# A change to a kernel

A Trainium2 kernel in raw Bass. Each change is traced through the code before it is run; then its result is given, and at the end why.

## The inputs

From the reference program:

~~~python
D_MODEL = 1024
BATCH = 1
SEQ = 1024
DEPTH = 2
PLE_DIM = 256
MIX_WIDTH = D_MODEL
N_EVEN = (DEPTH + 1) // 2
N_ODD = DEPTH // 2
DEEPNORM_ALPHA = (2.0 * DEPTH) ** 0.25
DEEPNORM_BETA = (8.0 * DEPTH) ** -0.25
LN_EPS = 1e-5
RMS_EPS = 1e-6
DN_HEADS = 4
DN_DK = 128
DN_DV = 128
DN_WIDTH = DN_HEADS * DN_DV
DN_QKV = 2 * DN_HEADS * DN_DK + DN_WIDTH
DN_AB = 4 * DN_HEADS
DN_CONV = 5
DN_CHUNK = 64
RK_HEADS = 8
RK_HEAD = 64
RK_WIDTH = RK_HEADS * RK_HEAD
RK_DECAY_LORA = 64
RK_ICLR_LORA = 64
RK_SHIFT = 3 * RK_WIDTH + 2 * RK_DECAY_LORA + RK_ICLR_LORA
RK_GN_EPS = 64e-5
EVEN_SPLITS = [DN_QKV, DN_QKV + DN_AB, DN_QKV + DN_AB + DN_WIDTH, DN_QKV + DN_AB + DN_WIDTH + RK_SHIFT]
EVEN_IN = DN_QKV + DN_AB + DN_WIDTH + RK_SHIFT + RK_WIDTH
RK_SPLITS = [RK_WIDTH, 2 * RK_WIDTH, 3 * RK_WIDTH, 3 * RK_WIDTH + RK_DECAY_LORA, 3 * RK_WIDTH + 2 * RK_DECAY_LORA]
HY_WIDTH = MIX_WIDTH
HY_ORDER = 2
HY_SHORT = 3
HY_EMB = 33
HY_FILTER_WIDTH = 64
HY_TARGET = 1e-2
def setup_inputs(seed=0):
    out = dict(first_inputs(seed))
    for name, value in second_inputs(seed + 1).items():
        if name != "x":
            out[name + "_2"] = value
    return out
def setup_inputs(seed=0):
    import zlib
    import numpy as np
    out = dict(_drawn_inputs(seed))
    spreads = {}
    factors = {'dn_norm': 8.0,
     'rk_w2': 8.0,
     'rk_a0': 8.0,
     'rk_a2': 2.967,
     'rk_k_k': 8.0,
     'rk_k_a': 8.0,
     'rk_r_k': 4.063,
     'rk_ln_w': 8.0,
     'rk_ln_b': 8.0,
     'hy_conv_b': 8.0,
     'hy_ffn_w1': 5.451,
     'hy_ffn_b1': 8.0,
     'hy_ffn_w2': 5.875,
     'hy_ffn_b2': 8.0,
     'hy_ffn_w3': 5.767,
     'hy_ffn_b3': 8.0,
     'hy_ffn_freq': 8.0,
     'hy_ffn_out': 5.511,
     'hy_deltas': 8.0,
     'ple_norm': 4.399,
     'ada_b_2': 3.422,
     'norm1_gain_2': 8.0,
     'mla_q_a_gain_2': 8.0,
     'mla_w_q_b_2': 3.943,
     'mla_kv_a_gain_2': 8.0,
     'mla_q_gain_2': 8.0,
     'mla_k_gain_2': 8.0,
     'nsa_q_gain_2': 8.0,
     'nsa_kc_gain_2': 8.0,
     'nsa_ks_gain_2': 8.0,
     'nsa_kw_gain_2': 8.0,
     'cmp_pos_k_2': 8.0,
     'cmp_w1_k_2': 5.369,
     'cmp_w2_k_2': 5.106,
     'cmp_pos_v_2': 8.0,
     'norm2_gain_2': 8.0}
    for name, (base, spread) in spreads.items():
        noise = np.random.default_rng([zlib.crc32(name.encode()), seed]).standard_normal(out[name].shape)
        drawn = base * np.exp(spread * noise) if base else spread * noise
        out[name] = jnp.asarray(drawn.astype(out[name].dtype))
    for name, factor in factors.items():
        out[name] = (out[name] * factor).astype(out[name].dtype)
    return out
~~~

## The kernel

This version passes the check below. Parts that the changes do not touch are left out, as marked.

~~~python
from contextlib import ExitStack
import numpy as np
import concourse.bass as bass
from concourse import mybir
F32 = mybir.dt.float32
I32 = mybir.dt.int32
F32R = mybir.dt.float32r
BF16 = mybir.dt.bfloat16
ALU = mybir.AluOpType
ACT = mybir.ActivationFunctionType
AX = mybir.AxisListType
ds = bass.ds
T = 1024
D = 1024
P = 128
H2 = 512
# ... lines 17 to 30 left out
    def sb(self, name, shape, dt=F32):
        return self.ctx.enter_context(self.nc.sbuf_tensor(f"{self.tag}_{name}", shape, dt))
# ... lines 33 to 36 left out
    def ps(self, name, shape, dt=F32):
        return self.ctx.enter_context(self.nc.psum_tensor(f"{self.tag}_{name}", shape, dt))
    def sem(self, name):
        self.sems.append(self.nc.alloc_semaphore(name=f"{self.tag}_{name}"))
        return self.sems[-1]
    def sem2(self, name):
        return [self.sem(f"{name}{u}") for u in range(2)]
# ... lines 44 to 66 left out
    def __init__(self, eng, sem, base=0):
        self.eng, self.sem, self.base, self.n = eng, sem, base, 0
# ... lines 69 to 98 left out
        raw, hi, lo = (t[:, u, :, :].rearrange("p k m -> p (k m)") for t in (self.raw, self.hi, self.lo))
# ... lines 100 to 111 left out
def rows(ap, r, n=P):
    return ap[ds(r, n), :]
# ... lines 114 to 131 left out
        self.a, self.dst, self.lo, self.count = a, dst, lo, hi - lo
        self.part = 0 if lo == 0 else 1
        self.c, self.silu_c, self.b, self.g, self.one = (st.sb("mod_" + n, [P, m]) for n, m in (
            ("c", 8), ("silu", 8), ("bias", 48), ("gains", 16), ("one", 1)))
# ... lines 136 to 138 left out
        self.ps = st.ps("mod_ps", [P, H2])
        self.const_in, self.one_set, self.silu_done, self.w_in, self.added, self.prod, self.vec, self.stored = (
            st.sem("mod_" + n) for n in ("const_in", "one_set", "silu_done", "w_in", "added", "prod", "vec", "stored"))
# ... lines 142 to 152 left out
        for lo, n in ((self.lo, self.count), (48 + 8 * self.part, 8)):
# ... lines 154 to 193 left out
        self.a, self.consts, self.dst = a, c, dst
        self.pi = st.sb("rope_int", [P, T], I32)
        self.pf, self.n, self.z = (st.sb("rope_" + x, [P, T]) for x in ("pos", "n", "z"))
        self.cols = st.sb("rope_cols", [P, 4, 3])
        self.const_in, self.vec, self.done, self.stored, self.float_pos = (
            st.sem("rope_" + x) for x in ("const_in", "vec", "done", "stored", "float_pos"))
# ... lines 200 to 218 left out
        for part in (PI_1, PI_2, PI_3):
# ... lines 220 to 265 left out
def linear(nc, tag, srcs, kt, wt, nt, dst, kind="copy", side=(), side_row=(0, 0), col=None, width=T,
           alpha=1.0, beside=None, split=True, unroll=False):
# ... lines 268 to 290 left out
        scale = st.sb("scale", [P, nt]) if col is not None else None
        ps = st.ps("ps", [P, 2, halves, H2])
        src_in, col_in = [st.sem(f"src_in{k}") for k in range(0 if kept_in else kt)], st.sem("col_in")
        side_in, prod, func, mid_done, out_ready, stored = (
            st.sem2(n) for n in ("side_in", "prod", "func", "mid_done", "out_ready", "stored"))
# ... lines 296 to 448 left out
def norm(nc, tag, src, kt, dst, scale, bias, eps, average, centre=False, gains=None):
# ... lines 450 to 464 left out
        const_in, mean_done, centred, squared, sq_used, root, inv, scaled = (
            st.sem(n) for n in ("const_in", "mean_done", "centred", "squared", "sq_used", "root", "inv", "scaled"))
        x_in = [st.sem(f"x_in{k}") for k in range(0 if kept_in else kt)]
        out_ready, stored, upper_done, lower_done = (
            st.sem(n) for n in ("out_ready", "stored", "upper_done", "lower_done"))
# ... lines 470 to 541 left out
def linear_conv(nc, tag, x, wt, nt, taps, w, dst, bias=False, silu=False, l2=None, shift=False,
                beside=None, fill=None):
    pad = taps // 2
    cols = taps + (1 if bias else 0)
# ... lines 546 to 559 left out
            ps = st.ps("ps", [P, 2, 2, H2])
        pp = st.ps("product", [P, 2, 2, H2])
        const_in, edges, mid_w = (st.sem(n) for n in ("const_in", "edges", "mid_w"))
        prod, pre_in, tap, silu_done, squared, summed, plus_eps, root, inv, out_ready, stored = (
            st.sem2(n) for n in ("prod", "pre_in", "tap", "silu_done", "squared", "summed", "plus_eps", "root",
                                 "inv", "out_ready", "stored"))
        last = os if l2 else (y if silu else acc)
# ... lines 567 to 728 left out
def delta_net(nc, tag, qkv, ab, a_log, dt_bias, consts, dst):
    NCH = T // P
    LV = 6
# ... lines 732 to 734 left out
        ident, tri, cap = st.sb("ident", [P, P]), st.sb("tri", [P, 2, P]), st.sb("cap", [P, 2, P])
        ident64, masks = st.sb("ident64", [P, RH]), st.sb("masks", [P, 2, LV, RH])
# ... lines 737 to 742 left out
        first = [st.ps(f"first{d}", [P, NH, P]) for d in range(2)]
        second = [st.ps(f"second{d}", [P, NH, P]) for d in range(2)]
        const_in, gate, gate_act, gate_t, zeroed = (
            st.sem(n) for n in ("const_in", "gate", "gate_act", "gate_t", "zeroed"))
# ... lines 747 to 755 left out
        at, x, xt, ys = ([st.sb(f"{n}{d}", [P, NH, RH]) for d in range(2)] for n in ("at", "x", "xt", "ys"))
# ... lines 757 to 759 left out
        last = [P - 1, 0]
# ... lines 761 to 924 left out
                    dve.tensor_tensor(turns[d][c % 2]["pt"][:, :, :], first[d][:, :, :], b["dt"][:, :, :], ALU.mult).then_inc(s["pt"], 1)
                def values(d, c):
                    s = per[d]
                    dve.wait_ge(s["v_turned"], c + 1)
                    dve.tensor_tensor(turns[d][c % 2]["vb"][:, :, :], first[d][:, :, :], bl4(beta_of(d, c)),
                                      ALU.mult).then_inc(s["v_scaled"], 1)
# ... lines 931 to 1266 left out
RH = 64
RPAIRS = 4
RCH = T // RH
def front(nc, tag, x, fill, wt, a, c, qkv, s_rk, gates, decayed, shared, last_decay):
    C = float(np.exp(-0.5))
    HT = H2
    NB, HB = T // P, HT // P
    groups = (("s1", "g0", "s5"), ("q0", "g1", "q1"), ("s2", "s6", "g2", "s8"), ("q2", "g3", "q3"),
              ("s3", "s7", "g4", "s9"), ("q4", "g5", "q5"), ("s10", "g6", "s11", "v0"), ("q6", "g7", "q7"), ("v1", "v2", "v3"))
    NU = 8
# ... lines 1277 to 1279 left out
    kind = [k for k, _ in order]
    source = [{"q": 0, "v": 8, "s": 12, "g": 26}[k] + i for k, i in order]
    at = {t: n for n, t in enumerate(order)}
# ... lines 1283 to 1295 left out
    with Stage(nc, tag) as st:
# ... lines 1297 to 1301 left out
        scales, fix, ident = st.sb("scales", [P, 8]), st.sb("fix", [P, 2]), st.sb("ident", [P, P])
        eps, ones, head_ones = fix[:, 0:1], fix[:, 1:2], st.sb("head_ones", [P, 2])
        l2r, l2i = st.sb("l2r", [P, NB]), st.sb("l2i", [P, NB])
        cw = st.sb("cols", [P, RPAIRS, 5])
# ... lines 1306 to 1316 left out
        spread, unit_spread_ps, unit, sums = (st.ps("spread", [P, HB, P]), st.ps("unit_spread", [P, HB, P]), st.ps("unit", [P, HB, P]),
                                              st.ps("sums", [P, H2]))
        w_in = st.sem2("w_in")
        x_in = [st.sem(f"x_in{k}") for k in range(8)]
        taps_in, const_in, fixed, edges, mid_w, w_upper, w_lower, upper_x, lower_x, prod, taken, tap = (
            st.sem(n) for n in ("taps_in", "const_in", "fixed", "edges", "mid_w", "w_upper", "w_lower", "upper_x", "lower_x",
                                "prod", "taken", "tap"))
# ... lines 1324 to 1328 left out
        scaled, projected, gated, sqd, summed, root, inv, spread_done, normed, scanned, expd, made, last_taken = (
            st.sem(n) for n in ("scaled", "projected", "gated", "sqd", "summed", "root", "inv", "spread_done", "normed", "scanned",
                                "expd", "made", "last_taken"))
        ring_left, k2_left = [st.sem(f"ring_left{n}") for n in range(5)], st.sem("k2_left")
        flat = lambda t: t.rearrange("p h t -> p (h t)")
        chunks = lambda t: t.rearrange("p (c t) -> p c t", t=RH)
        HC = HT // RH
# ... lines 1336 to 1731 left out
def rwkv(nc, tag, decayed, shared, last_decay, consts, early, yk, early_in, prefetch):
    LV = 6
# ... lines 1734 to 1737 left out
        ident, masks = st.sb("ident", [P, RH]), st.sb("masks", [P, 2, LV, RH])
        strict, incl = st.sb("strict", [P, 2, RH]), st.sb("incl", [P, 2, RH])
        banks = [[st.ps(f"bank{n}{d}", [P, 2 * RPAIRS, RH]) for n in "aydg"] for d in range(2)]
        const_in, state_zeroed = st.sem("const_in"), st.sem("state_zeroed")
# ... lines 1742 to 1750 left out
        first, second = slice(0, RPAIRS), slice(RPAIRS, 2 * RPAIRS)
# ... lines 1752 to 2001 left out
def mixer_outputs(nc, tag, mix, early, yk, early_in, early_count, gates, shared, c, dn_cols, rk_cols):
    order = ("d0", "d1", "r0", "d2", "r1", "d3", "r2", "r3")
    NT, NB = len(order), T // P
    rk = [m[0] == "r" for m in order]
    tile = [int(m[1]) for m in order]
    before = [sum(rk[:j]) for j in range(NT + 1)]
# ... lines 2008 to 2012 left out
        ident, ones64, centre, one = (st.sb(n, [P, P]) for n in ("ident", "ones64", "centre", "one"))
        dn_w, rk_w, eps = st.sb("dn_w", [P, 4, 3]), st.sb("rk_w", [P, 4, 3]), st.sb("eps", [P, 2])
        root, inv = st.sb("root", [P, 2, 2 * NB]), st.sb("inv", [P, 2, 2 * NB])
# ... lines 2016 to 2223 left out
def hyena_project(nc, tag, x, fill, wt, w, dst, a, c, pm, inv_norm):
    NT, TAPS, HW = 24, 3, 64
    NU, PER_Q, FIRST = 32, 8, 6
# ... lines 2227 to 2474 left out
CLASSES = (0, 2, 1, 3)
# ... lines 2476 to 2826 left out
ROPE_THETA = 500000.0
QB = T // P
NCMP = 63
SCALE_M, SCALE_N = 96 ** -0.5, 64 ** -0.5
# ... lines 2831 to 2854 left out
def projections(nc, tag, hn, a, c, mod, rope, outs):
    SLOTS = prep_slots()
# ... lines 2857 to 2876 left out
    MB, MOD_LO, MOD_N = 2, 16, 32
# ... lines 2878 to 3025 left out
                def beside(s, k):
                    if k == 3 and s >= 1 and s - 1 in sums:
                        sum_squares(s - 1)
                    if s in SPREADS and k in (2, 6):
                        spread_out(SPREADS[s][k // 4])
                    if s in TURNED and k == 5:
                        turn_tokens(TURNED[s])
                    if s == 12 and k == 6:
                        pe.wait_ge(pb_used, user["mod"])
                        pe.wait_ge(added, 8 * MOD_N // MB)
                        for n in range(MOD_N):
                            mm = pe.matmul(pb[:, 0, n:n + 1], acc[:, n, :], one[:, :], start=True, stop=True)
                        mm.then_inc(pb_done, 1)
# ... lines 3039 to 3330 left out
def nsa_attention(nc, tag, qn, ksw, vs, vw, sel, pct, vc, gates, c, dst):
# ... lines 3332 to 3356 left out
    with Stage(nc, tag) as st:
# ... lines 3358 to 3384 left out
        with nc.Block(no_gpsimd_drain=True) as block:
            @block.gpsimd
            def _(pool):
# ... lines 3388 to 3391 left out
                for g in range(2):
                    for x, src in enumerate((vs, vw)):
                        values = src.rearrange("(b p) c -> p b c", p=P)[:, :, g * 64:g * 64 + 64]
# ... lines 3395 to 3416 left out
            def _(pe):
# ... lines 3418 to 3425 left out
                def scores(x):
# ... lines 3427 to 3431 left out
                    masked = [(at, 0 if j == b else 1) for at, (kind, j) in enumerate(blocks)
# ... lines 3433 to 3444 left out
                def turn_maxima(u):
                    take(m_copied, u + 1)
                    pe.wait_ge(m_ready, u + 1)
                    for r in range(4):
                        mm = pe.matmul(ps[0:32, 0, r * P:(r + 1) * P], mq[:, u % 2, r, :], identb[:, :], start=True, stop=True)
                    mm.then_inc(m_turned, 1)
                def turned_scores(s):
                    u, i, _, step = flat[s]
                    g, b, _, _, _ = units[u]
                    pe.wait_ge(expd, max(s - 1, 0))
                    for n, (x, j) in enumerate(step):
                        lo = 64 * n
                        pe.matmul(pst[:, 2 * (s % 2) + n, :].rearrange("p (r t) -> p r t", t=P),
                                  k[g][x][lo:lo + 64, j * P:(j + 1) * P], q[g][lo:lo + 64, :, b * P:(b + 1) * P],
                                  start=True, stop=False)
                    for n, (x, j) in enumerate(step):
                        mask = 0 if j == b else 1 if x == 1 and j == b - 2 else None
                        if mask is not None:
                            pe.matmul(pst[:, 2 * (s % 2) + n, :], identb[:, :],
                                      maskt[:, mask, :, :].rearrange("p r t -> p (r t)"), start=False, stop=False)
                    pe.wait_ge(m_copied, u + 1)
                    for n, (x, j) in enumerate(step):
                        mm = pe.matmul(pst[:, 2 * (s % 2) + n, :], rowb[:, j if x == 0 else 8, :], mt[:, u % 2, :],
                                       start=False, stop=True)
                    mm.then_inc(st_done, 1)
                def values(s):
                    u, i, _, step = flat[s]
                    g, b, w0, _, _ = units[u]
                    pe.wait_ge(v_in[g], 32)
                    pe.wait_ge(expd, s + 1)
                    for n, (x, j) in enumerate(step):
                        first, last = j == (0, w0)[x], j == b
                        if first:
                            pe.wait_ge((sel_read, win_read)[x], u)
                        for r in range(4):
                            mm = pe.matmul(sums(x)[:, r, :], pt[:, s % 3, n, r * P:(r + 1) * P], v[x][:, j, g, :],
                                           start=(first and r == 0), stop=(last and r == 3))
                    mm.then_inc(pv_done, 1)
# ... lines 3483 to 3500 left out
                for s in range(NS + 2):
                    if s < NS:
                        u, i, last, _ = flat[s]
# ... lines 3504 to 3517 left out
            def _(dve):
                def reduce(x):
                    u, p, blocks, last = x
                    g, b, w0, _, _ = units[u]
                    dve.wait_ge(scored, chunk_no(x) + 1)
                    pieces = segments(blocks)
                    for n, (kind, at, j, count) in enumerate(pieces):
                        src = ps[:, :, at * P:(at + count) * P]
                        if kind == 0:
                            op = dve.tensor_reduce(bm[:, 2 * p:2 * p + 2, 2 * j:2 * (j + count)],
                                                   src.rearrange("p h (n t) -> p h n t", t=64), AX.X, ALU.max)
                        else:
                            op = dve.tensor_reduce(wm[:, 2 * p:2 * p + 2, j - w0:j - w0 + count],
                                                   src.rearrange("p h (n t) -> p h n t", t=P), AX.X, ALU.max)
                    op.then_inc(reduced, 1)
                    if last:
                        row_maxima(u, chunk_no(x) + 1)
                def row_maxima(u, chunks):
                    g, b, w0, _, _ = units[u]
                    nb, nw, y = 2 * b + 2, b - w0 + 1, mq[:, u % 2, :, :]
                    lists = sl[:, g, b, 0:nb].unsqueeze(1).to_broadcast([P, 4, nb])
                    part = lambda n: y[:, :, 16 + n:20 + n:3].rearrange("p r k -> p k r")
# ... lines 3540 to 3554 left out
                def normalise(u, x, s):
                    g, b, _, _, _ = units[u]
                    n = 2 * u + x
                    gate = gt[:, b, 12 * g + 1 + x:12 * g + 12:3].unsqueeze(2)
                    dve.wait_ge(pv_done, s + 1)
                    dve.reciprocal(rs[:, x, :].unsqueeze(2), sums(x)[:, :, 64:65]).then_inc(inv, 1)
                    dve.wait_ge(inv, n + 1)
                    dve.tensor_tensor(rs[:, x, :].unsqueeze(2), rs[:, x, :].unsqueeze(2), gate, ALU.mult).then_inc(gated, 1)
                    dve.wait_ge(gated, n + 1)
                    factor = rs[:, x, :].unsqueeze(2).to_broadcast([P, 4, 64])
                    if x == 0:
                        dve.wait_ge(f_turned, max(u - 1, 0))
                        dve.tensor_tensor(comb[:, u % 2, :, :], sums(0)[:, :, 0:64], factor, ALU.mult).then_inc(sel_read, 1)
                    else:
                        dve.tensor_tensor(wpart[:, :, :], sums(1)[:, :, 0:64], factor, ALU.mult).then_inc(win_read, 1)
                        dve.wait_ge(win_read, u + 1)
                        dve.wait_ge(sel_read, u + 1)
                        dve.tensor_tensor(comb[:, u % 2, :, :], comb[:, u % 2, :, :], wpart[:, :, :],
                                          ALU.add).then_inc(summed, 1)
# ... lines 3574 to 3585 left out
                for s in range(NS + 1):
# ... lines 3587 to 3589 left out
                    for u in range(NU):
                        if s >= 1 and sel_step[u] == s - 1:
                            normalise(u, 0, s - 1)
                        if s >= 1 and last_step[u] == s - 1:
                            normalise(u, 1, s - 1)
                    if s < NS:
                        for x in ahead[s][1]:
                            reduce(x)
            @block.scalar
            def _(act):
                def copy_maxima(u):
                    act.wait_ge(m_turned, u + 1)
                    if u >= 2:
                        act.wait_ge(st_done, last_step[u - 2] + 1)
                    act.activation(mt[:, u % 2, :], ps[0:32, 0, :], ACT.Copy).then_inc(m_copied, 1)
                def copy_back(u):
                    g, b, _, _, _ = units[u]
                    act.wait_ge(f_turned, u + 1)
                    act.activation(ob[g][:, :, b * P:(b + 1) * P], ps[:, 0, 0:2 * P].rearrange("p (h t) -> p h t", t=P),
                                   ACT.Copy).then_inc(f_copied, 1)
                copy_maxima(0)
                for s in range(NS + 2):
                    if s < NS:
                        u, i, last, step = flat[s]
                        act.wait_ge(st_done, s + 1)
                        act.wait_ge(pv_done, max(s - 2, 0))
                        act.activation(pt[:, s % 3, 0:len(step), :], pst[:, 2 * (s % 2):2 * (s % 2) + len(step), :], ACT.Exp,
                                       scale=SCALE_N).then_inc(expd, 1)
                        if last and u + 1 < NU:
                            copy_maxima(u + 1)
# ... lines 3620 to 3638 stand in the diff
        pos = [st.sb(f"pos{m}", [P, 16]) for m in range(2)]
        pc, hid = st.sb("pc", [P, 4]), st.sb("hid", [P, 4, N2])
# ... lines 3641 to 3644 left out
        cm, row, add = st.sb("cm", [P, QB, NCMP]), st.sb("row", [P, QB]), st.sb("add", [P, 2, QB, 16])
        gt = st.sb("gt", [P, QB, 24])
        qs = st.sb("qs", [64, 2, 8, P])
        e, pg = (st.sb(n, [P, 8, NCMP]) for n in ("e", "pg"))
        s = kg[1][:, 0, 0:8 * NCMP].rearrange("p (h n) -> p h n", n=NCMP)
        smx, ssm, sc, gn = (st.sb(n, [P, 8]) for n in ("smx", "ssm", "sc", "gn"))
# ... lines 3651 to 3668 stand in the diff
        qs_in = st.sem2("qs_in")
        s_scored, vec, s_expd, sum_t, sum_c, imp_mm, pg_t, pg_c, pct_stored, sel_stored, pe_carried, dve_carried = (
            st.sem(n) for n in ("s_scored", "vec", "s_expd", "sum_t", "sum_c", "imp_mm", "pg_t", "pg_c", "pct_stored", "sel_stored",
                                "pe_carried", "dve_carried"))
# ... lines 3673 to 3686 stand in the diff
                    sp.dma_start(w1[m][:, :, :], a["cmp_w1_" + name]).then_inc(cmp_in, 16)
                    sp.dma_start(kg[m][0:64, :, :], by_group).then_inc(cmp_in, 16)
                    sp.dma_start(kg[m][64:128, :, 0:T - 1], by_group[:, :, 1:T]).then_inc(cmp_in, 16)
# ... lines 3690 to 3696 stand in the diff
                for x, y in ((av[:, :], c["avg64"][0:64, 0:64]), (ro[:, :], c["rot_n"][0:64, 0:64]), (g[:, :], a["kc_gain"])):
                    sp.dma_start(x, y).then_inc(cmp_in, 16)
                for n in range(2):
                    sp.dma_start(cs[:, n, :], table[n][0:64]).then_inc(cmp_in, 16)
                for h in range(2, 4):
                    head(h)
# ... lines 3703 to 3716 stand in the diff
                    if n >= 2:
                        pool.wait_ge(s_scored, n - 1)
                    src = qn.rearrange("(h d) t -> d h t", d=64)[:, :, n * P:(n + 1) * P]
# ... lines 3720 to 3725 stand in the diff
                    if n + 2 < QB:
# ... lines 3727 to 3733 left out
                pool.wait_ge(sel_stored, 16 * QB)
                pool.wait_ge(pct_stored, 16 * QB)
            @block.tensor
            def _(pe):
                def compress(n):
                    m, hh, part = n // 4, n // 2 % 2, n % 2
                    pe.wait_ge(cmp_in, 16 * 15)
                    out = hidden[:, 2 * m + hh, :]
                    for l in range(16):
                        if part == 0:
# ... lines 3744 to 3749 left out
                def compress_tail(n):
# ... lines 3751 to 3763 left out
                    elif n == 3:
                        pe.wait_ge(cvec, 4)
                        pe.matmul(pn, ro[:, :], xn[:, :], start=True, stop=True).then_inc(turned, 1)
                def select(n):
                    b = block_at(n, 0)
                    if b is not None:
# ... lines 3770 to 3772 left out
                        for r in range(8):
                            mm = pe.matmul(scores[:, r, 0:NCMP], qs[:, b % 2, r, :], kn[:, r // 4 * NCMP:(r // 4 + 1) * NCMP],
# ... lines 3775 to 3777 left out
                    if b is not None:
                        pe.wait_ge(vec, NV * b + 10)
                        carry(pe, pe_carried)
                        for gg in range(2):
                            tr = pe.transpose(pst[:, gg, :], ssum[:, gg, :], ident[:, :])
                        tr.then_inc(sum_t, 1)
# ... lines 3784 to 3789 left out
                    for half in range(2):
                        b = block_at(n, 4 + half)
                        if b is not None:
                            if half == 0:
                                pe.wait_ge(vec, NV * b + 11)
                            else:
                                pe.wait_ge(pg_c, 2 * b + 1)
# ... lines 3797 to 3815 stand in the diff
                    else:
# ... lines 3817 to 3839 stand in the diff
                by_block = lambda t, n, b: t[:, b:b + 1, :].to_broadcast([P, n, t.shape[2]])
                def compress_tail(n):
# ... lines 3842 to 3849 left out
                    elif n == 2:
                        dve.wait_ge(rooted, 1)
                        ch(dve.reciprocal(ri[:, :], rt[:, :]))
# ... lines 3853 to 3856 left out
                    else:
                        dve.wait_ge(turned, 1)
# ... lines 3859 to 3863 left out
                def select(n):
# ... lines 3865 to 3873 left out
                    if b is not None:
# ... lines 3875 to 3878 left out
                        ch(dve.tensor_reduce(ssm[:, :], e[:, :, :], AX.X, ALU.add))
                        ch(dve.reciprocal(sc[:, :], ssm[:, :]))
                        ch(dve.tensor_scalar(sc[:, :], sc[:, :], row[:, b:b + 1], None, ALU.mult))
                        ch(dve.tensor_tensor(e[:, :, :], e[:, :, :], wide(sc[:, :]), ALU.mult))
                        ch(dve.tensor_reduce(ssum[:, :, :], e[:, :, :].rearrange("p (g r) n -> p g n r", g=2), AX.X, ALU.add))
# ... lines 3884 to 3892 left out
                    if b is not None:
# ... lines 3894 to 3896 left out
                        for gg in range(2):
                            carry(dve, dve_carried)
                            ch(dve.max(top[:, gg, :], imp[:, gg, :]))
                            carry(dve, dve_carried)
# ... lines 3901 to 3925 stand in the diff
                        dve.wait_ge(cmp_in, 16 * 15)
                    elif TAIL <= n < FIRST:
                        compress_tail(n - TAIL)
                    elif n >= FIRST:
# ... lines 3930 to 3935 stand in the diff
                    b = block_at(n, 0)
                    if b is not None:
                        act.wait_ge(vec, NV * b + 3)
                        act.activation(e[:, :, :], s[:, :, :], ACT.Exp, scale=SCALE_N).then_inc(s_expd, 1)
                    b = block_at(n, 2)
                    if b is not None:
                        act.wait_ge(sum_t, b + 1)
                        act.wait_ge(imp_mm, b)
                        act.activation(st_[:, :, :], pst, ACT.Copy).then_inc(sum_c, 1)
                    for half in range(2):
                        b = block_at(n, 4 + half)
                        if b is not None:
# ... lines 3948 to 3973 stand in the diff
                            act.activation(hid[:, i, :], hidden[:, i, 0:N2], ACT.Silu, bias=pc[:, i:i + 1]).then_inc(silu_done, 1)
# ... lines 3975 to 3977 left out
                    elif n == TAIL + 1:
                        act.wait_ge(cvec, 2)
# ... lines 3980 to 3985 stand in the diff
        SLOTS += [("gu", 22 * part + n) for n in range(22)] + [("dn", 8 * part + n) for n in range(8)]
    NS = len(SLOTS)
# ... lines 3988 to 3991 left out
    with Stage(nc, tag) as st:
# ... lines 3993 to 3996 left out
        side, ya, yb = (st.sb(n, [P, 2, T]) for n in ("side", "ya", "yb"))
        cols = st.sb("cols", [P, 32])
        avg, one, bias = st.sb("avg", [P, P]), st.sb("one", [P, 1]), st.sb("bias", [P, 2])
        rinv = side[:, 1, :]
# ... lines 4001 to 4007 left out
        w_in, side_in, dn_side_in = st.sem2("w_in"), st.sem2("side_in"), st.sem("dn_side_in")
# ... lines 4009 to 4011 left out
        x2_made, x_hi_done, x_lo_done, squared, summed, root, inv = (
            st.sem(n) for n in ("x2_made", "x_hi_done", "x_lo_done", "squared", "summed", "root", "inv"))
        x2_stored, dn_stored = st.sem2("x2_stored"), st.sem2("dn_stored")
        tapped, tap_sum, tap_done, bias_mm, bias_in, scaled, up_scaled, silu_done, ff_made, dn_made = (
            st.sem(n) for n in ("tapped", "tap_sum", "tap_done", "bias_mm", "bias_in", "scaled", "up_scaled", "silu_done", "ff_made", "dn_made"))
        raw_of = lambda s: raw[:, 0:11, :] if deep(s) == 11 else raw[:, 8 * (s % 2):8 * (s % 2) + deep(s), :]
        with nc.Block(no_gpsimd_drain=True) as block:
# ... lines 4019 to 4066 left out
            def _(pe):
# ... lines 4068 to 4079 left out
                for s, (kind, n) in enumerate(SLOTS):
# ... lines 4081 to 4085 left out
                    for k in range(deep(s)):
# ... lines 4087 to 4100 left out
                        for h_ in range(2):
                            half = slice(h_ * H2, (h_ + 1) * H2)
# ... lines 4103 to 4108 left out
            def _(act):
# ... lines 4110 to 4118 left out
                for s, (kind, n) in enumerate(SLOTS):
# ... lines 4120 to 4126 left out
                    elif kind == "wo":
# ... lines 4128 to 4131 left out
                        act.activation(x_hi[:, n, :].bitcast(F32R), yb[:, n % 2, :], ACT.Identity,
                                       scale=cols[:, G_N2 + n:G_N2 + n + 1], bias=0.0).then_inc(x_hi_done, 1)
# ... lines 4134 to 4443 left out
def first_block(nc, a, c, dram, mod, rope):
# ... lines 4445 to 4447 left out
    with nc.sbuf_tensor("last_decay", [P, 2, RPAIRS, RCH], F32) as last_decay:
# ... lines 4449 to 4464 left out
def block_end(nc, a, c, dram, n, x, mix, held=None):
    KT = 8
# ... lines 4467 to 4719 left out
~~~

## The check

Each version is built for the chip and then run in the instruction-level simulator with its race detector on. The run must end, and the outputs must be finite and agree with the reference within bounds. A version can fail by a data race, a semaphore race, a deadlock, NaN or inf, wrong values, a read of memory that it has not written, or a refusal by the build. The simulator fills memory that was never written with NaN and refuses most reads of bytes that still belong to an earlier tile.

## Change 1, to the kernel above

~~~diff
--- before.py
+++ after.py
@@ -3620,19 +3620,43 @@
                     for u in range(NU):
                         if last_step[u] + 2 == s or (s == NS + 1 and last_step[u] + 2 > s):
                             copy_back(u)
+def mla_plan():
+    units = []
+    for u in range(16):
+        first = 4 * (u % 2)
+        chunks = [(b, lo, min(lo + H2, (b + 1) * P)) for b in range(first, first + 4) for lo in range(0, (b + 1) * P, H2)]
+        units.append((u // 2, first, chunks, list(range(first + 4))))
+    return units
 def mla_select(nc, tag, qm, km, vm, c, dst, qn, gates, k_src, v_src, a, table, vc_dst, pct_dst, sel_dst):
     H, NP, N2, NV = 8, 8 * QB, 2 * NCMP, 18
     GROUP0, TAIL, FIRST, STRIDE = 7, 15, 19, 6
     block_at = lambda n, step: (n - step - FIRST) // STRIDE if n - step >= FIRST and (n - step - FIRST) % STRIDE == 0 \
         and (n - step - FIRST) // STRIDE < QB else None
+    units = mla_plan()
+    NU = len(units)
+    steps = [(u, i, j) for u, unit in enumerate(units) for i, j in enumerate(unit[3])]
+    NS = len(steps)
+    last_step = [max(x for x in range(NS) if steps[x][0] == u) for u in range(NU)]
+    first_col = lambda u, j: max(0, (j - units[u][1]) * P)
+    ITEMS = [("chunk", u, i) for u in range(2) for i in range(len(units[u][2]))] + [("turn", 0, 0)]
+    for u, i, _ in steps:
+        if i == 1 and u + 1 < NU:
+            ITEMS.append(("turn", u + 1, 0))
+        if u + 2 < NU:
+            ITEMS.append(("chunk", u + 2, i))
+    item_no = {x: n for n, x in enumerate(ITEMS)}
+    chunk_no = {x: n for n, x in enumerate(x for x in ITEMS if x[0] == "chunk")}
+    side_of = [[] for _ in range(NS)]
+    for n in range(GROUP0, NP + 3):
+        side_of[15 + (n - GROUP0) * 13 // 10].append(n)
     with Stage(nc, tag) as st:
-        q, k = st.sb("q", [96, H, T]), st.sb("k", [96, H, T])
-        v = st.sb("v", [P, QB, 64 * H])
-        causal, ident = st.sb("causal", [P, T]), st.sb("ident", [P, P])
-        sb, pr = st.sb("scores", [P, 3, T]), st.sb("p", [P, 3, T])
-        pt = st.sb("pt", [P, 2, QB, P])
-        mx, nb, sm, rs = (st.sb(n, [P, 3]) for n in ("mx", "nb", "sm", "rs"))
-        ob = st.sb("ob", [64, 2, T])
+        q, k = st.sb("q", [97, H, T]), st.sb("k", [97, H, T])
+        v = st.sb("v", [P, QB, H, P])
+        ident, negid, masks = st.sb("ident", [P, P]), st.sb("negid", [P, P]), st.sb("masks", [P, 4, P])
+        identb, maskb = st.sb("identb", [P, P], BF16), st.sb("maskb", [P, 2, P], BF16)
+        pt = st.sb("pt", [P, 3, H2])
+        mp, mx = st.sb("mp", [P, 4, 2]), st.sb("mx", [P, 3, 4])
+        rs, ob = st.sb("rs", [64, H2]), st.sb("ob", [64, 2, H2])
         kg = [st.sb(f"kg{m}", [P, 2, T]) for m in range(2)]
         w1 = [st.sb(f"w1{m}", [P, 16, 256]) for m in range(2)]
         w2 = [st.sb(f"w2{m}", [P, 2, 64]) for m in range(2)]
@@ -3651,18 +3675,19 @@
         ssum, st_ = st.sb("ssum", [P, 2, NCMP]), st.sb("sumt", [NCMP, 2, P])
         imp, rep, top, sel = (st.sb(n, [P, 2, w]) for n, w in (("imp", 16), ("rep", 16), ("top", 8), ("sel", 16)))
         pts = kg[0][0:NCMP, 0, :].rearrange("n (h t) -> n h t", t=P)
-        ps, ppt = st.ps("ps", [P, 2, T]), st.ps("ppt", [P, QB, P])
-        po, side = st.ps("po", [64, 4, P]), st.ps("side", [P, H2])
+        ps, pt_ps = st.ps("ps", [P, 3, H2]), st.ps("turned", [P, 2, H2])
+        po, side = st.ps("po", [P, 2, H2]), st.ps("side", [P, H2])
         hidden = side[:, 0:4 * (N2 + 1)].rearrange("p (n c) -> p n c", c=N2 + 1)
         scores = side[:, :].rearrange("p (h c) -> p h c", c=64)
         pk, pn, pv = side[0:64, 0:N2], side[0:64, N2:2 * N2], side[0:NCMP, 256:384]
         pst = side[0:NCMP, 0:256].rearrange("p (g t) -> p g t", t=P)
         pi = side[:, 256:288]
         ppg = side[0:NCMP, :].rearrange("p (h t) -> p h t", t=P)
-        const_in, cmp_in, sel_in, scored, masked, maxed, nb_ready, expd, inv, scaled, p_turned, p_copied, p_used, o_copied = (
-            st.sem(n) for n in ("const_in", "cmp_in", "sel_in", "scored", "masked", "maxed", "nb_ready", "expd", "inv", "scaled",
-                                "p_turned", "p_copied", "p_used", "o_copied"))
-        qk_in, v_in, stored = [st.sem(f"qk_in{h}") for h in range(H)], st.sem2("v_in"), st.sem2("stored")
+        const_in, cmp_in, sel_in, made, ones_set, scored, reduced, m_ready, m_turned, m_copied, st_done, expd, pv_done, inv, normed = (
+            st.sem(n) for n in ("const_in", "cmp_in", "sel_in", "made", "ones_set", "scored", "reduced", "m_ready", "m_turned",
+                                "m_copied", "st_done", "expd", "pv_done", "inv", "normed"))
+        head_in, stored = [st.sem(f"head_in{h}") for h in range(H)], st.sem2("stored")
+        NMADE = 3
         h_mm, pos_out, silu_done, kv_mm, v_out, cvec, sq_done, summed, rooted, turned, by_sin, vc_stored = (
             st.sem(n) for n in ("h_mm", "pos_out", "silu_done", "kv_mm", "v_out", "cvec", "sq_done", "summed", "rooted",
                                 "turned", "by_sin", "vc_stored"))
@@ -3673,14 +3698,13 @@
         with nc.Block(no_gpsimd_drain=True) as block:
             @block.sync
             def _(sp):
-                sp.dma_start(causal[:, :], c["causal"]).then_inc(const_in, 16)
-                sp.dma_start(ident[:, :], c["ident"]).then_inc(const_in, 16)
                 def head(h):
-                    sp.dma_start(q[:, h, :], rows(qm, P * h, 96)).then_inc(qk_in[h], 16)
-                    sp.dma_start(k[:, h, :], rows(km, P * h, 96)).then_inc(qk_in[h], 16)
-                def values(u):
-                    cols = slice(256 * u, 256 * u + 256)
-                    sp.dma_start(v[:, :, cols], vm.rearrange("(b p) c -> p b c", p=P)[:, :, cols]).then_inc(v_in[u], 16)
+                    sp.dma_start(q[0:96, h, :], rows(qm, P * h, 96)).then_inc(head_in[h], 16)
+                    sp.dma_start(k[0:96, h, :], rows(km, P * h, 96)).then_inc(head_in[h], 16)
+                    if h == 0:
+                        sp.dma_start(ident[:, :], c["ident"]).then_inc(const_in, 16)
+                        sp.dma_start(masks[:, :, :], c["att_masks"]).then_inc(const_in, 16)
+                    sp.dma_start(v[:, :, h, 0:64], vm.rearrange("(b p) c -> p b c", p=P)[:, :, 64 * h:64 * h + 64]).then_inc(head_in[h], 16)
                 def weights(m):
                     src, name = (k_src, v_src)[m], "kv"[m]
                     by_group = src.rearrange("(g d) t -> d g t", g=2)
@@ -3690,7 +3714,6 @@
                     sp.dma_start(w2[m][:, :, :], a["cmp_w2_" + name]).then_inc(cmp_in, 16)
                     sp.dma_start(pos[m][:, :], a["cmp_pos_" + name]).then_inc(cmp_in, 16)
                 head(0)
-                values(0)
                 head(1)
                 weights(0)
                 weights(1)
@@ -3703,14 +3726,14 @@
                 for x, y in ((ov[:, :], c["overlap"]), (cm[:, :, :], c["cmp_mask"]), (row[:, :], c["row_valid"]),
                              (add[:, :, :, :], c["imp_add"]), (gt[:, :, :], gates.rearrange("(b p) n -> p b n", p=P))):
                     sp.dma_start(x, y).then_inc(sel_in, 16)
-                values(1)
                 for h in range(4, 8):
                     head(h)
-                for h in range(H):
-                    sp.wait_ge(o_copied, QB * h + QB)
-                    sp.dma_start(rows(dst, 64 * h, 64), ob[:, h % 2, :]).then_inc(stored[h % 2], 16)
-                for u in range(2):
-                    sp.wait_ge(stored[u], 16 * (H // 2))
+                for u in range(NU):
+                    sp.wait_ge(normed, u + 1)
+                    cols = slice(u % 2 * H2, u % 2 * H2 + H2)
+                    sp.dma_start(rows(dst, 64 * units[u][0], 64)[:, cols], ob[:, u % 2, :]).then_inc(stored[u % 2], 16)
+                for n in range(2):
+                    sp.wait_ge(stored[n], 16 * (NU // 2))
             @block.gpsimd
             def _(pool):
                 def queries(n):
@@ -3720,6 +3743,12 @@
                     pool.dma_start(qs[:, n % 2, :, :], src).then_inc(qs_in[n % 2], 16)
                 queries(0)
                 queries(1)
+                for h in range(H):
+                    if h:
+                        pool.wait_ge(ones_set, 2 * h)
+                    pool.memset(k[96:97, h, :], 1.0).then_inc(ones_set, 1)
+                    pool.wait_ge(ones_set, 2 * h + 1)
+                    pool.memset(v[:, :, h, 64:P], 1.0).then_inc(ones_set, 1)
                 pool.wait_ge(v_out, 1)
                 pool.dma_start(vc_dst, vo[:, :, :]).then_inc(vc_stored, 16)
                 for n in range(QB):
@@ -3797,19 +3826,57 @@
                             for r in range(4):
                                 tr = pe.transpose(ppg[:, r, :], pg[:, 4 * half + r, :], ident[:, :])
                             tr.then_inc(pg_t, 1)
-                pe.wait_ge(const_in, 32)
-                for n in range(NP + 3):
-                    if n < NP:
-                        h, b = n // QB, n % QB
-                        w = (b + 1) * P
-                        if b == 0:
-                            pe.wait_ge(qk_in[h], 32)
-                        pe.wait_ge(masked, max(n - 1, 0))
-                        for lo in range(0, w, H2):
-                            hi = min(w, lo + H2)
-                            mm = pe.matmul(ps[:, n % 2, lo:hi], q[:, h, b * P:(b + 1) * P], k[:, h, lo:hi], start=True, stop=True)
-                        mm.then_inc(scored, 1)
-                    if GROUP0 <= n < GROUP0 + 8:
+                def ring_slot(x):
+                    n = item_no[x]
+                    if n >= 3:
+                        kind, u, _ = ITEMS[n - 3]
+                        if kind == "chunk":
+                            pe.wait_ge(reduced, chunk_no[ITEMS[n - 3]] + 1)
+                        else:
+                            pe.wait_ge(m_copied, u + 1)
+                    return ps[:, n % 3, :]
+                def row_scores(x):
+                    _, u, i = x
+                    h, _, chunks, _ = units[u]
+                    b, lo, hi = chunks[i]
+                    out = ring_slot(x)
+                    pe.wait_ge(head_in[h], 48)
+                    last = hi == (b + 1) * P
+                    mm = pe.matmul(out[:, 0:hi - lo], q[0:96, h, b * P:(b + 1) * P], k[0:96, h, lo:hi], start=True, stop=not last)
+                    if last:
+                        pe.wait_ge(made, NMADE)
+                        mm = pe.matmul(out[:, hi - lo - P:hi - lo], identb[:, :], maskb[:, 0, :], start=False, stop=True)
+                    mm.then_inc(scored, 1)
+                def turn_maxima(u):
+                    out = ring_slot(("turn", u, 0))
+                    pe.wait_ge(made, NMADE)
+                    pe.wait_ge(m_ready, u + 1)
+                    for n in range(4):
+                        mm = pe.matmul(out[96:97, n * P:(n + 1) * P], mx[:, u % 3, n:n + 1], negid[:, :], start=True, stop=True)
+                    mm.then_inc(m_turned, 1)
+                def turned_scores(x):
+                    u, _, j = steps[x]
+                    h, first, _, _ = units[u]
+                    lo = first_col(u, j)
+                    pe.wait_ge(ones_set, 2 * h + 2)
+                    pe.wait_ge(expd, max(x - 1, 0))
+                    pe.wait_ge(m_copied, u + 1)
+                    out = pt_ps[:, x % 2, :]
+                    mm = pe.matmul(out[:, lo:H2], k[:, h, j * P:(j + 1) * P], q[:, h, first * P + lo:first * P + H2], start=True, stop=j < first)
+                    if j >= first:
+                        mm = pe.matmul(out[:, lo:lo + P], identb[:, :], maskb[:, 1, :], start=False, stop=True)
+                    mm.then_inc(st_done, 1)
+                def values(x):
+                    u, i, j = steps[x]
+                    h, first, _, js = units[u]
+                    lo = first_col(u, j)
+                    if i == 0:
+                        pe.wait_ge(normed, max(u - 1, 0))
+                    pe.wait_ge(expd, x + 1)
+                    pe.matmul(po[:, u % 2, lo:H2], v[:, j, h, :], pt[:, x % 3, lo:H2], start=(i == 0), stop=(i == len(js) - 1)
+                              ).then_inc(pv_done, 1)
+                def beside(n):
+                    if n < GROUP0 + 8:
                         compress(n - GROUP0)
                     elif TAIL <= n < FIRST:
                         compress_tail(n - TAIL)
@@ -3817,23 +3884,21 @@
                         if n == FIRST:
                             pe.wait_ge(sel_in, 80)
                         select(n)
-                    if 2 <= n < NP + 2:
-                        m = n - 2
-                        pe.wait_ge(scaled, m + 1)
-                        pe.wait_ge(p_copied, m)
-                        for j in range(m % QB + 1):
-                            tr = pe.transpose(ppt[:, j, :], pr[:, m % 3, j * P:(j + 1) * P], ident[:, :])
-                        tr.then_inc(p_turned, 1)
-                    if n >= 3:
-                        m = n - 3
-                        h, b = m // QB, m % QB
-                        if b == 0:
-                            pe.wait_ge(v_in[h // 4], 16)
-                        pe.wait_ge(p_copied, m + 1)
-                        pe.wait_ge(o_copied, m)
-                        for j in range(b + 1):
-                            mm = pe.matmul(po[:, m % 4, :], v[:, j, 64 * h:64 * h + 64], pt[:, m % 2, j, :], start=(j == 0), stop=(j == b))
-                        mm.then_inc(p_used, 1)
+                for x in ITEMS[0:item_no[("turn", 0, 0)]]:
+                    row_scores(x)
+                turn_maxima(0)
+                for x in range(NS + 1):
+                    if x < NS:
+                        u, i, _ = steps[x]
+                        turned_scores(x)
+                        if i == 1 and u + 1 < NU:
+                            turn_maxima(u + 1)
+                        if u + 2 < NU:
+                            row_scores(("chunk", u + 2, i))
+                        for n in side_of[x]:
+                            beside(n)
+                    if x >= 1:
+                        values(x - 1)
             @block.vector
             def _(dve):
                 wide = lambda t: t.unsqueeze(2).to_broadcast([P, 8, NCMP])
@@ -3901,25 +3966,40 @@
                             ch(dve.match_replace(rep[:, gg, :], top[:, gg, :], imp[:, gg, :], -3e38))
                         ch(dve.tensor_tensor(sel[:, :, :], rep[:, :, :], imp[:, :, :], ALU.is_equal))
                         ch(dve.tensor_scalar(sel[:, :, :], sel[:, :, :], NEG, None, ALU.mult))
-                dve.wait_ge(const_in, 32)
-                for n in range(NP + 3):
-                    if n < NP:
-                        b, u = n % QB, n % 3
-                        w = (b + 1) * P
-                        dve.wait_ge(scored, n + 1)
-                        dve.wait_ge(expd, max(n - 2, 0))
-                        dve.tensor_tensor(sb[:, u, 0:w], ps[:, n % 2, 0:w], causal[:, (QB - 1 - b) * P:], ALU.add).then_inc(masked, 1)
-                        dve.wait_ge(masked, n + 1)
-                        dve.reduce_max(mx[:, u:u + 1], sb[:, u, 0:w], AX.X).then_inc(maxed, 1)
-                        dve.wait_ge(maxed, n + 1)
-                        dve.tensor_scalar(nb[:, u:u + 1], mx[:, u:u + 1], -SCALE_M, None, ALU.mult).then_inc(nb_ready, 1)
-                    if 1 <= n <= NP:
-                        m = n - 1
-                        w, u = (m % QB + 1) * P, m % 3
-                        dve.wait_ge(expd, m + 1)
-                        dve.reciprocal(rs[:, u:u + 1], sm[:, u:u + 1]).then_inc(inv, 1)
-                        dve.wait_ge(inv, m + 1)
-                        dve.tensor_scalar(pr[:, u, 0:w], pr[:, u, 0:w], rs[:, u:u + 1], 1.0, ALU.mult, ALU.mult).then_inc(scaled, 1)
+                def reduce(x):
+                    _, u, i = x
+                    _, first, chunks, _ = units[u]
+                    b, lo, hi = chunks[i]
+                    n = item_no[x]
+                    dve.wait_ge(scored, chunk_no[x] + 1)
+                    last = i == len(chunks) - 1
+                    if first == 0:
+                        if i == 0 and u >= 3:
+                            dve.wait_ge(m_turned, u - 2)
+                        op = dve.tensor_reduce(mx[:, u % 3, b:b + 1], ps[:, n % 3, 0:hi - lo], AX.X, ALU.max).then_inc(reduced, 1)
+                        if last:
+                            dve.wait_ge(reduced, chunk_no[x] + 1)
+                            dve.sem_inc(m_ready, 1)
+                    else:
+                        dve.tensor_reduce(mp[:, b - first, lo // H2:lo // H2 + 1], ps[:, n % 3, 0:hi - lo], AX.X, ALU.max).then_inc(reduced, 1)
+                        if last:
+                            dve.wait_ge(reduced, chunk_no[x] + 1)
+                            if u >= 3:
+                                dve.wait_ge(m_turned, u - 2)
+                            dve.tensor_reduce(mx[:, u % 3, :], mp[:, :, :], AX.X, ALU.max).then_inc(m_ready, 1)
+                            dve.wait_ge(m_ready, u + 1)
+                def normalise(u, part):
+                    if part < 2:
+                        half = slice(256 * part, 256 * part + 256)
+                        dve.wait_ge(pv_done, last_step[u] + 1)
+                        dve.wait_ge(normed, u)
+                        dve.reciprocal(rs[:, half], po[64:P, u % 2, half]).then_inc(inv, 1)
+                    else:
+                        dve.wait_ge(inv, 2 * u + 2)
+                        if u >= 2:
+                            dve.wait_ge(stored[u % 2], 16 * (u // 2))
+                        dve.tensor_tensor(ob[:, u % 2, :], po[0:64, u % 2, :], rs[:, :], ALU.mult).then_inc(normed, 1)
+                def beside(n):
                     if n == GROUP0 + 7:
                         dve.wait_ge(h_mm, 1)
                         dve.tensor_copy(pc[:, :], hidden[:, :, N2:N2 + 1].rearrange("p n c -> p (n c)")).then_inc(pos_out, 1)
@@ -3930,6 +4010,22 @@
                         if n == FIRST:
                             dve.wait_ge(sel_in, 80)
                         select(n)
+                dve.wait_ge(const_in, 32)
+                dve.tensor_copy(identb[:, :], ident[:, :]).then_inc(made, 1)
+                dve.tensor_copy(maskb[:, :, :], masks[:, 0:3:2, :]).then_inc(made, 1)
+                dve.tensor_scalar(negid[:, :], ident[:, :], -1.0, None, ALU.mult).then_inc(made, 1)
+                for x in ITEMS[0:item_no[("turn", 0, 0)]]:
+                    reduce(x)
+                for x in range(NS):
+                    u, i, _ = steps[x]
+                    if u + 2 < NU:
+                        reduce(("chunk", u + 2, i))
+                    if u >= 1 and 1 <= i <= 3:
+                        normalise(u - 1, i - 1)
+                    for n in side_of[x]:
+                        beside(n)
+                for part in range(3):
+                    normalise(NU - 1, part)
             @block.scalar
             def _(act):
                 def select(n):
@@ -3948,26 +4044,12 @@
                             act.wait_ge(pg_t, 2 * b + half + 1)
                             act.wait_ge(pct_stored, 16 * b)
                             act.activation(pts[:, 4 * half:4 * half + 4, :], ppg, ACT.Copy).then_inc(pg_c, 1)
-                for n in range(NP + 4):
-                    if n >= 4:
-                        m = n - 4
-                        h, b = m // QB, m % QB
-                        act.wait_ge(p_used, m + 1)
-                        if b == 0:
-                            act.wait_ge(stored[h % 2], 16 * (h // 2))
-                        act.activation(ob[:, h % 2, b * P:(b + 1) * P], po[:, m % 4, :], ACT.Copy).then_inc(o_copied, 1)
-                    if n < NP:
-                        w, u = (n % QB + 1) * P, n % 3
-                        act.wait_ge(nb_ready, n + 1)
-                        act.wait_ge(p_turned, max(n - 2, 0))
-                        act.activation(pr[:, u, 0:w], sb[:, u, 0:w], ACT.Exp, scale=SCALE_M, bias=nb[:, u:u + 1],
-                                       accum_out=sm[:, u:u + 1]).then_inc(expd, 1)
-                    if 2 <= n < NP + 2:
-                        m = n - 2
-                        nj = m % QB + 1
-                        act.wait_ge(p_turned, m + 1)
-                        act.wait_ge(p_used, max(m - 1, 0))
-                        act.activation(pt[:, m % 2, 0:nj, :], ppt[:, 0:nj, :], ACT.Copy).then_inc(p_copied, 1)
+                def copy_maxima(u):
+                    act.wait_ge(m_turned, u + 1)
+                    first = units[u][1] * P
+                    act.activation(q[96:97, units[u][0], first:first + H2], ps[96:97, item_no[("turn", u, 0)] % 3, :], ACT.Copy
+                                   ).then_inc(m_copied, 1)
+                def beside(n):
                     if n == GROUP0 + 7:
                         for i in range(4):
                             act.wait_ge(pos_out, 1)
@@ -3980,6 +4062,17 @@
                         act.activation(rt[:, :], rt[:, :], ACT.Sqrt).then_inc(rooted, 1)
                     elif n >= FIRST:
                         select(n)
+                copy_maxima(0)
+                for x in range(NS):
+                    u, i, j = steps[x]
+                    lo = first_col(u, j)
+                    act.wait_ge(st_done, x + 1)
+                    act.wait_ge(pv_done, max(x - 2, 0))
+                    act.activation(pt[:, x % 3, lo:H2], pt_ps[:, x % 2, lo:H2], ACT.Exp, scale=SCALE_M).then_inc(expd, 1)
+                    if i == 1 and u + 1 < NU:
+                        copy_maxima(u + 1)
+                    for n in side_of[x]:
+                        beside(n)
 def closing(nc, tag, o_mla, o_nsa, merge, h, x2, low, out, a, c, mod):
     SLOTS = [("mg", n) for n in range(16)] + [("wo", n) for n in range(8)]
     for part in range(2):
~~~

### Trace

1. The diff in order.
- `mla_plan`: 16 units, two per head.
- Item/step tables: `ITEMS`, `steps`, `side_of`.
- SBUF: `q`,`k` grow to 97 partitions. `v` is padded to 128 columns per head. `causal`, `sb`, `pr`, `sm` go. `negid`, `masks`, bf16 copies, `mp`, `mx`, `rs` and a smaller `ob` come.
- PSUM: `ps` 3 banks, `pt_ps` 2, `po` 2, `side` 1.
- Semaphores: `head_in[h]`, `made`, `ones_set`, `reduced`, `m_ready`, `m_turned`, `m_copied`, `st_done`, `pv_done`, `normed`.
- SP: new head loads and stores by unit. Pool: memsets of ones. PE, DVE and ACT: main loops replaced, side work moved into `beside(n)`.

2. Space. The changed SBUF was about 64+16+4.5+24+8+8 KiB and becomes about 64+32+3.75+6+6 KiB, so it shrinks. PSUM is 3+2+2+1 = 8 banks, which is exactly all of them, and each `H2` slice fills one bank.

3. Plan by hand. Even u has `first`=0, chunks (0,0,128), (1,0,256), (2,0,384), (3,0,512), and 4 steps. Odd u has `first`=4, chunks b=4..7 with lo=0 and lo=512, so 8 chunks and 8 steps. Units u and u+2 have the same count, so `("chunk", u+2, i)` always exists and covers the unit. NS = 8*12 = 96. The last side item n=66 lands at 15+59*13//10 = 91, inside 96, and successive n never share a step. The old set of side indices, 7..66, is kept.

4. Ring of `ps`. Items 0..11 are chunks and 12 is turn 0. Step 0 adds 13, step 1 adds 14 (turn 1) and 15, step 2 adds 16, step 3 adds 17. PE issues in that order. Item 15 needs `m_copied` 1; item 17 needs turn 1 copied, `m_copied` 2, which ACT supplies at its step 1 after exp(1). Is a bank overwritten while read? Item n waits for item n-3's reader, so no. Near the end, turn 15 at u=14, i=1 waits for the third last chunk, one of unit 15 that DVE reduced in unit 13. It closes.

5. Do DVE's counts match? Chunks are numbered in `ITEMS` order and DVE reduces them in that order. Even units write `mx[:, u % 3, b:b+1]` for all four b. The last one waits `reduced` and then does `sem_inc(m_ready, 1)`. Odd units fill all eight entries of `mp`, wait `reduced`, reduce to `mx`, and wait `m_ready >= u+1`. The next sequencer increment therefore cannot pass the previous engine increment, and the next overwrite of `mp` is also behind that wait. Slot u%3 was last read by turn u-3, and `dve.wait_ge(m_turned, u - 2)` covers it in both branches.

6. Turned maxima. `mx` column [128,1] against `negid` gives -max on PSUM partition 96, and ACT copies it to `q[96:97]`, same partition. Is start partition 96 legal with one column? The Trainium skill's TensorE page says the output's start partition picks the column tile and lists 96 as allowed. Four `start=True` writes to one bank clear only bits, and nothing accumulates there. The row is copied before use: `pe.wait_ge(m_copied, u + 1)`. ACT writes the other 512 columns of the head while PE may read the first, so the bytes are disjoint.

7. Who fills the 97th row of `k` and the padding of `v`? Pool memsets both; `ones_set` reaches 2h+2 and PE waits that in `turned_scores` before the matching `values`. `head_in[h]` gets q, k and v, 3*16 = 48, the waited number. `ident` and `masks` give `const_in` 32; DVE waits it and makes three copies, and PE waits `made` 3.

8. Values of the scores. K=97 gives k·q - max; exp scales by `SCALE_M`. Masks: `maskb` holds masks 0 and 2. The row chunk adds mask 0 to its last 128 columns; for (4,512,640) that is [0:128]. The turned score adds mask 1 of `maskb` at `lo:lo+P` for j>=first. That mask 2 is the transposed diagonal rests on the constants left out. Columns below `lo` are never read: exp and `values` both use `lo:H2`, and j=0 starts the full 512 columns of `po`.

9. Rotation of steps. `turned_scores(x)` waits `expd` x-1, so exp(x-2) has left bank x%2. ACT waits `pv_done` x-2, so values(x-3) has left `pt` slot x%3. Step 0 needs nothing; step 50 waits 49 and 48; step 95 waits 94 and 93. values(95) issues at x=96.

10. `po` and normalising. Unit u's first values waits `normed` u-1, so unit u-2 is read out. `normalise(u-1, 0)` waits `pv_done` last+1, which PE issues during i=0 of unit u, before DVE's i=1 step can hold anything PE needs. `rs` is rewritten only after `normed` u; the multiply waits `inv` 2u+2. Reciprocal reads partitions 64..127 and writes 0..63, both quadrant starts; it has one tensor input. The multiply has one PSUM input. `ob` reuse waits `stored[u%2]` 16*(u//2), and each unit's store follows the earlier one on that semaphore. The final wait is 16*8 = 128 for eight stores each.

11. Side work against the main loop. Can `beside` close a cycle? PE's beside at x precedes values(x-1). ACT at x needs only values(x-3), and DVE at i=1 needs values of the preceding unit, issued an iteration earlier. Neither waits for something behind PE's beside at the same x. The loop variable i in ACT's beside is local to the function, so `i == 1` is not disturbed. The transposes' `ident` is ordered through `made`. The internals of `select` are left out but keep their order on each engine.

12. Names. The PSUM tensor "turned" shares its string with the semaphore "turned"; whether the builder keeps one namespace is not shown, and the Python variables `pt_ps` and `turned` differ. `sm`, `pr`, `sb` and `causal` have no printed later use.

13. Weighing. No race, missing wait or index slip was found. The riskiest new access is the row at partition 96, written by PE, copied by ACT and read in the K=97 matmul; `m_copied >= u+1` closes it. What remains is builder acceptance and the unseen constants. The forecast is a pass.

Verdict before the run: it passes the check (chance of passing: 80 in 100).

### Result

The version passed the check. It also gave the right result on a Trainium2 chip.

## Why change 1 passed

A near version failed with a data race:

~~~text
RaceCondition: Serialization hazard (Pool instruction with Q7 core 0 writing SBUF partitions 96-111 then Pool instruction with Q7 core 6 writing SBUF partitions 96-111): the earlier instruction is Pool instruction #396 and engine Pool is only synchronized with Pool instructions through #393 when the current instruction issues; two Q7 cores both reading, or both writing, the same 16 SBUF partitions at the same time can corrupt data and hang the Pool engine (seen on trn2 hardware). Make the Pool engine wait for the earlier instruction's completion before it issues the current one.
Earlier instruction:
[cut]
~~~

From that version to this one:

~~~diff
--- before.py
+++ after.py
@@ -3745,5 +3745,8 @@
                 queries(1)
                 for h in range(H):
+                    if h:
+                        pool.wait_ge(ones_set, 2 * h)
                     pool.memset(k[96:97, h, :], 1.0).then_inc(ones_set, 1)
+                    pool.wait_ge(ones_set, 2 * h + 1)
                     pool.memset(v[:, :, h, 64:P], 1.0).then_inc(ones_set, 1)
                 pool.wait_ge(v_out, 1)
~~~

The weakest place is the Pool queue. `pool.memset(k[96:97, h, :], 1.0)` starts at partition 96, so Q7 core 0 serves partitions 96-111. `pool.memset(v[:, :, h, 64:P], 1.0)` starts at partition 0, so core 6 serves the same 96-111. The buffers differ, but the partitions coincide. Issue order does not close this: the Trainium skill's GPSIMD page says that consecutive Pool instructions are no barrier between cores. The deciding rule, that two cores must not write one block of 16 partitions at once even in different tensors, comes from the message and is settled as real on trn2.

`pool.wait_ge(ones_set, 2 * h + 1)` makes the `v` memset wait for this head's `k` memset. `pool.wait_ge(ones_set, 2 * h)` makes the next `k` memset wait for the previous head's `v` memset. The near version lacked both. Its message names core 0 first and core 6 second, which is a `k` memset followed by a `v` memset, the pair that the first of these waits orders; which head it was is not printed. The reverse pair alone was not run.

The trace in hindsight. The forecast was right. Recounted: 96 steps, side item 66 at step 91, `ones_set` 2h+2, `head_in` 48, final stores 128, and SBUF falling from 124.5 to 111.75 KiB in the listed tiles. The gap is step 7: it sees both Pool memsets and follows them only to PE, never asking whether the two may overlap on Pool. Step 13 then ranks the partition 96 row through `m_copied`, and misses the core 0 and core 6 pair. Steps 8, 11 and 12 leaned on left-out constants, the inside of `select` and an unshown namespace; the pass on simulator and chip settles the mask values and the shared name "turned" for this version.

To carry over. When a change puts Pool compute instructions with different start partitions next to each other, count the Q7 cores from each operand's start, and look for a completion wait wherever different cores reach the same 16 partitions, even in different tensors.
